# A change to a kernel

A Trainium2 kernel in Tile. Each change is traced through the code before it is run; then its result is given, and at the end why.

## The inputs

From the reference program:

~~~python
D_MODEL = 1024
BATCH = 1
SEQ = 512
DEPTH = 1
N_META = 16
ATTN_HEADS = 4
ATTN_DK = 64
ATTN_DV = 2 * ATTN_DK
ATTN_WIDTH = ATTN_HEADS * ATTN_DV
CONV_WIDTH = D_MODEL - ATTN_WIDTH
CONV_K = 3
MIX_WIDTH = ATTN_WIDTH + CONV_WIDTH
Q_COLS = ATTN_HEADS * 2 * ATTN_DK
K_COLS = Q_COLS
V_COLS = ATTN_WIDTH
IN_COLS = Q_COLS + K_COLS + V_COLS + 3 * CONV_WIDTH
Q_BLOCK = 128
REL_BUCKETS = 32
REL_MAX_DIST = 128
PEER_HEADS = 8
PEER_NKEYS = 128
PEER_N = PEER_NKEYS * PEER_NKEYS
PEER_DQ = 256
PEER_TOPK = 16
PEER_CHUNK = 256
DEEPNORM_ALPHA = (2 * DEPTH) ** 0.25
DEEPNORM_BETA = (8 * DEPTH) ** -0.25
LN_EPS = 1e-5
RMS_EPS = 1e-5
NEG_BIG = -1e30
kernel_name = "hymba_diffattn_shortconv_peer_deepnorm"
_first_inputs = setup_inputs
_narrow_inputs = setup_inputs
~~~

The reference program's inputs, by name, type and shape:

~~~text
x: float32 [1, 512, 1024]
meta_tokens: float32 [16, 1024]
ln_in_g: float32 [1024]
ln_in_b: float32 [1024]
rel_bias: float32 [32, 4]
w_in: float32 [1, 1024, 3072]
conv_w: float32 [1, 3, 512]
lambda_q1: float32 [1, 64]
lambda_k1: float32 [1, 64]
lambda_q2: float32 [1, 64]
lambda_k2: float32 [1, 64]
subln_g: float32 [1, 128]
w_out: float32 [1, 1024, 1024]
ln1_g: float32 [1, 1024]
ln1_b: float32 [1, 1024]
peer_w_q: float32 [1, 1024, 2048]
peer_sub_keys: float32 [1, 8, 2, 128, 128]
peer_u: float32 [1, 16384, 1024]
peer_v: float32 [1, 16384, 1024]
ln2_g: float32 [1, 1024]
ln2_b: float32 [1, 1024]
~~~

## The kernel

This version passes the check below.

~~~python
import math
from contextlib import ExitStack
import numpy as np
import concourse.bass as bass
import concourse.tile as tile
from concourse import mybir
F32 = mybir.dt.float32
F16 = mybir.dt.float16
I32 = mybir.dt.int32
U32 = mybir.dt.uint32
AF = mybir.ActivationFunctionType
OP = mybir.AluOpType
AX = mybir.AxisListType
P = 128
D = 1024
KT = D // P
NM = 16
T = 512
NT = T // P
L = NM + T
H = 4
DK = 64
PH = 8
NK = 128
K = 16
ALPHA = 2.0 ** 0.25
EPS = 1e-5
NEG = -1e30
LAM0 = 0.8 - 0.6 * math.exp(0.0)
WS = 256.0
GS = 64.0
RW = 655
NB = 32
DT = 3
TD = DT * P
CT = 32
TB = 16
LAG = 3
LATE = 4
GG = 4
NSP = 40
NR = 16
SIDE = 3.1
def _bcast(ap, n):
    return bass.AP(tensor=ap.tensor, offset=ap.offset, ap=[[0, P], [1, n]])
def build(tc, A, out):
    nc = tc.nc
    V, S, G, PE, SY = nc.vector, nc.scalar, nc.gpsimd, nc.tensor, nc.sync
    PSUM, DRAM = bass.MemoryType.PSUM, bass.MemoryType.DRAM
    st = ExitStack()
    per = st.enter_context(tc.tile_pool(name="per", bufs=1))
    small = st.enter_context(tc.tile_pool(name="small", bufs=4))
    dram = st.enter_context(tc.tile_pool(name="dram", bufs=1, space=DRAM))
    psA = st.enter_context(tc.tile_pool(name="psA", bufs=2, space=PSUM))
    ps_ = st.enter_context(ExitStack())
    psB = ps_.enter_context(tc.tile_pool(name="psB", bufs=6, space=PSUM))
    def bank(dt=F32):
        return psB.tile([P, 512 if dt == F32 else 1024], dt, name="b" if dt == F32 else "bh", tag="b")
    def bankA():
        return psA.tile([P, 512], F32, name="pa")
    x1 = [per.tile([P, D], F32, name=f"x1_{i}") for i in range(NT)]
    tTh = per.tile([P, KT, L], F16, name="tTh")
    tTl = per.tile([P, KT, L], F16, name="tTl")
    ident = per.tile([P, P], F16, name="ident")
    mhalf = per.tile([P, 1], F32, name="mhalf")
    V.memset(mhalf, -0.5)
    def rstd(var, n, eps, w=1):
        ve = small.tile([P, w], F32, name="ve")
        y = small.tile([P, w], F32, name="ry")
        t = small.tile([P, w], F32, name="rt")
        G.tensor_scalar(ve[:n], var, eps, None, op0=OP.add)
        G.tensor_tensor(y[:n], ve[:n], mhalf[:n].to_broadcast([n, w]), op=OP.pow)
        G.tensor_tensor(t[:n], y[:n], y[:n], op=OP.mult)
        G.tensor_tensor(t[:n], t[:n], ve[:n], op=OP.mult)
        G.tensor_scalar(t[:n], t[:n], -0.5, 1.5, op0=OP.mult, op1=OP.add)
        G.tensor_tensor(y[:n], y[:n], t[:n], op=OP.mult)
        return y
    def layer_norm(x, n, g, b, halves=None):
        stt = small.tile([P, 2, 6], F32, name="bst")
        mv = small.tile([P, 2], F32, name="bmv")
        for c in range(2):
            V.bn_stats(stt[:n, c, :], x[:n, c * 512:(c + 1) * 512])
        V.bn_aggr(mv[:n], stt[:n])
        r = rstd(mv[:n, 1:2], n, EPS)
        for c in range(2) if halves else (None,):
            cs = slice(0, D) if c is None else slice(c * 512, c * 512 + 512)
            y = x[:n, cs]
            V.scalar_tensor_tensor(y, y, mv[:n, 0:1], g[:n, cs], op0=OP.subtract, op1=OP.mult)
            V.scalar_tensor_tensor(y, y, r[:n], b[:n, cs], op0=OP.mult, op1=OP.add)
            if halves:
                halves(cs)
    def split(hi, lo, src, scale):
        S.activation(hi, src, AF.Copy, scale=scale)
        V.scalar_tensor_tensor(lo, src, scale, hi, op0=OP.mult, op1=OP.subtract)
    rw = ExitStack()
    wst = rw.enter_context(tc.tile_pool(name="wst", bufs=3, side="right"))
    def split_rows(x, n, pool):
        xh = pool.tile([P, D], F16, name="xh")
        xl = pool.tile([P, D], F16, name="xl")
        S.activation(xh[:n], x[:n], AF.Copy)
        V.tensor_tensor(xl[:n], x[:n], xh[:n], op=OP.subtract)
        return xh, xl
    def rows_to_T(xs, n, c0, dve=False):
        for s, d in zip(xs, (tTh, tTl)):
            p = bank(F16).rearrange("p (k t) -> p k t", k=KT)
            for k in range(KT):
                PE.transpose(p[:, k, :n], s[:n, k * P:(k + 1) * P], ident[:n, :n])
            (S.copy if d is tTh and not dve else V.tensor_copy)(d[:, :, c0:c0 + n], p[:, :, :n])
    def load_w(src, nb):
        wh = wst.tile([P, KT, 512], F16, name="wh")
        wl = wst.tile([P, KT, 512], F16, name="wl")
        for j in range(4):
            w = wst.tile([P, 2, 512], F32, name="w", bufs=4)
            s = slice(j * 2, j * 2 + 2)
            SY.dma_start(w, src[nb, :, s, :])
            split(wh[:, s, :], wl[:, s, :], w, WS)
        return wh, wl
    def mm3(o, lh, ll, rh, rl, nk, first=True, last=True):
        n = 0
        for k in range(nk):
            for a, b in ((lh, rh), (lh, rl), (ll, rh)):
                m = PE.matmul(o, a(k), b(k), start=first and n == 0, stop=last and n == 3 * nk - 1)
                n += 1
        return m
    def top16(o, oi, x, tmp):
        V.max(o[:, 0:8], x)
        V.max_index(oi[:, 0:8], o[:, 0:8], x)
        V.match_replace(out=tmp, in_to_replace=o[:, 0:8], in_values=x, imm_value=-3.0e38)
        V.max(o[:, 8:16], tmp)
        V.max_index(oi[:, 8:16], o[:, 8:16], tmp)
    with ExitStack() as s1:
        q = s1.enter_context(tc.tile_pool(name="q", bufs=1))
        lnv = [q.tile([P, D], F32, name=f"lnv{j}") for j in range(2)]
        xm = q.tile([NM, D], F32, name="xm", tag="gc")
        SY.dma_start(x1[0], A["x"][0:P, :])
        SY.dma_start(lnv[0], _bcast(A["ln_in_g"], D))
        SY.dma_start(lnv[1], _bcast(A["ln_in_b"], D))
        SY.dma_start(ident, A["ident"])
        SY.dma_start(x1[1], A["x"][P:2 * P, :])
        bias = [q.tile([P, L], F32, name=f"bias{h}") for h in range(H)]
        lam = q.tile([P, 1], F32, name="lam")
        ld = q.tile([P, 2], F32, name="ld")
        sg = q.tile([P, P], F32, name="sg")
        cw = q.tile([P, 4, 3], F32, name="cw")
        wk = s1.enter_context(tc.tile_pool(name="wk", bufs=2))
        lv = wk.tile([P, 4, DK], F32, name="lv", tag="y", bufs=1)
        qh = q.tile([P, H, T], F16, name="qh")
        ql = q.tile([P, H, T], F16, name="ql")
        kh = q.tile([P, H, L], F16, name="kh")
        kl = q.tile([P, H, L], F16, name="kl")
        vh = q.tile([P, NT, T], F16, name="vh")
        vl = q.tile([P, NT, T], F16, name="vl")
        vm = q.tile([P, H, 2, P], F16, name="vm")
        V.memset(vm, 0.0)
        mixh = q.tile([P, KT, T], F16, name="mixh")
        mixl = q.tile([P, KT, T], F16, name="mixl")
        gc = q.tile([P, 4, 2 + T], F32, name="gc", tag="gc")
        def projT(w, c, r0, r1):
            p = bank()
            cs = slice(c * P, (c + 1) * P)
            mm3(p[:, :r1 - r0], lambda k: w[0][:, k, cs], lambda k: w[1][:, k, cs],
                lambda k: tTh[:, k, r0:r1], lambda k: tTl[:, k, r0:r1], KT)
            return p[:, :r1 - r0]
        W = {}
        def tile_v(i):
            n = NM if i < 0 else P
            r0 = 0 if i < 0 else NM + i * P
            x = xm if i < 0 else x1[i]
            if i == 0:
                xh = wk.tile([P, D], F16, name="xh")
                xl = wk.tile([P, D], F16, name="xl")
                def half(cs):
                    S.activation(xh[:, cs], x[:, cs], AF.Copy)
                    V.tensor_tensor(xl[:, cs], x[:, cs], xh[:, cs], op=OP.subtract)
                layer_norm(x, n, *lnv, halves=half)
                rows_to_T((xh, xl), n, r0)
            else:
                layer_norm(x, n, *lnv)
                rows_to_T(split_rows(x, n, wk), n, r0)
            if "v" not in W:
                W["v"] = load_w(A["w_in"], 2)
                SY.dma_start(xm, A["meta_tokens"])
                for k in range(2, NT):
                    SY.dma_start(x1[k], A["x"][k * P:(k + 1) * P, :])
            wv = W["v"]
            a, b = tTh[:, :, r0:r0 + n], tTl[:, :, r0:r0 + n]
            if i < 0:
                a, b = (wk.tile([P, KT, P], F16, name=f"xrep{e}", tag=t) for e, t in enumerate(("xh", "xl")))
                for d, s in ((a, tTh), (b, tTl)):
                    S.copy(d.rearrange("p k (r t) -> p k r t", t=NM),
                           s[:, :, :NM].unsqueeze(2).to_broadcast([P, KT, P // NM, NM]))
            p = bank()
            mm3(p, lambda k: a[:, k, :], lambda k: b[:, k, :],
                lambda k: wv[0][:, k, :], lambda k: wv[1][:, k, :], KT)
            if i < 0:
                for m in range(2):
                    o = lambda r: vm[r, :, m, :]
                    f = lambda r: p[r].rearrange("p (h d) -> p h d", h=H)
                    r = slice(m * 64, m * 64 + 64)
                    S.activation(o(r), f(r), AF.Copy, scale=1.0 / WS)
                    r = slice(m * 64 + 32, m * 64 + 64)
                    V.scalar_tensor_tensor(o(r), f(r), 1.0 / WS, o(r), op0=OP.mult, op1=OP.subtract)
            else:
                split(vh[:, i, :], vl[:, i, :], p, 1.0 / WS)
        for i in range(NT):
            tile_v(i)
        wkk = load_w(A["w_in"], 1)
        oh = wk.tile([NB + 1, RW], F32, name="bkt", tag="lg")
        SY.dma_start(oh, A["bucket"])
        rb = wk.tile([NB + 1, H], F32, name="rb", bufs=1)
        V.memset(rb[NB:NB + 1, :], NEG)
        SY.dma_start(rb[:NB, :], A["rel_bias"])
        row = wk.tile([H, RW], F32, name="row", tag="lg")
        for c0, c1 in ((0, 512), (512, RW)):
            p = bank()
            PE.matmul(p[:H, :c1 - c0], rb, oh[:, c0:c1], start=True, stop=True)
            S.activation(row[:, c0:c1], p[:H, :c1 - c0], AF.Copy, scale=DK ** 0.5)
        drow = dram.tile([H, RW], F32, name="drow")
        scr = dram.tile([H, P, RW], F32, name="scr")
        S.dma_start(drow, row)
        dr, sk = drow[:, :], scr[:, :, :]
        G.dma_start(scr, bass.AP(tensor=dr.tensor, offset=dr.offset, ap=[[RW, H], [0, P], [1, RW]]))
        for h in range(H):
            G.dma_start(bias[h], bass.AP(tensor=sk.tensor, offset=sk.offset + h * P * RW + 127,
                                         ap=[[RW - 1, P], [1, L]]))
        for j, n in enumerate(("lambda_q1", "lambda_k1", "lambda_q2", "lambda_k2")):
            SY.dma_start(lv[:, j, :], _bcast(A[n], DK))
        SY.dma_start(sg, _bcast(A["subln_g"], P))
        SY.dma_start(cw, A["conv_w"])
        wq_ = load_w(A["w_in"], 0)
        for h in range(H):
            split(kh[:, h, NM:], kl[:, h, NM:], projT(wkk, h, NM, L), 1.0 / WS)
        tile_v(-1)
        for h in range(H):
            split(kh[:, h, :NM], kl[:, h, :NM], projT(wkk, h, 0, NM), 1.0 / WS)
        SY.dma_start(lnv[0], _bcast(A["ln1_g"], D))
        SY.dma_start(lnv[1], _bcast(A["ln1_b"], D))
        for i in range(NT):
            S.activation(x1[i], x1[i], AF.Copy, scale=ALPHA)
        for j in range(2):
            V.scalar_tensor_tensor(lv[:, 2 * j, :], lv[:, 2 * j, :], 1.0, lv[:, 2 * j + 1, :],
                                   op0=OP.mult, op1=OP.mult, accum_out=ld[:, j:j + 1])
        S.activation(ld, ld, AF.Exp)
        V.tensor_tensor(lam, ld[:, 0:1], ld[:, 1:2], op=OP.subtract)
        V.tensor_scalar(lam, lam, LAM0, None, op0=OP.add)
        V.tensor_scalar(sg, sg, 1.0 - LAM0, None, op0=OP.mult)
        for h in range(H):
            split(qh[:, h, :], ql[:, h, :], projT(wq_, h, NM, L), 1.0 / WS)
        def conv_gc(c):
            if c == 0:
                W["gc"] = load_w(A["w_in"], 4)
            S.activation(gc[:, c, :2], projT(W["gc"], c, NM - 2, NM), AF.Copy, scale=1.0 / WS)
            S.activation(gc[:, c, 2:], projT(W["gc"], c, NM, L), AF.Copy, scale=1.0 / WS)
        def conv_z(c):
            if c == 0:
                W["z"] = load_w(A["w_in"], 5)
            for s, r0, r1 in ((slice(0, 2), NM - 2, NM), (slice(2, 2 + T), NM, L)):
                V.scalar_tensor_tensor(gc[:, c, s], projT(W["z"], c, r0, r1), 1.0 / WS, gc[:, c, s],
                                       op0=OP.mult, op1=OP.mult)
        def conv_gb(c):
            if c == 0:
                W["gb"] = load_w(A["w_in"], 3)
            y = wk.tile([P, T], F32, name="y", bufs=1)
            V.tensor_scalar(y, gc[:, c, 2:], cw[:, c, 2:3], None, op0=OP.mult)
            V.scalar_tensor_tensor(y, gc[:, c, 1:1 + T], cw[:, c, 1:2], y, op0=OP.mult, op1=OP.add)
            V.scalar_tensor_tensor(y, gc[:, c, :T], cw[:, c, 0:1], y, op0=OP.mult, op1=OP.add)
            V.scalar_tensor_tensor(y, projT(W["gb"], c, NM, L), 1.0 / WS, y, op0=OP.mult, op1=OP.mult)
            S.activation(mixh[:, 4 + c, :], y, AF.Copy)
            V.tensor_tensor(mixl[:, 4 + c, :], y, mixh[:, 4 + c, :], op=OP.subtract)
        def out_proj(i, nb):
            for b in range(2):
                if ("wo", b) not in W:
                    W["wo", b] = load_w(A["w_out"], b)
            p = bank()
            w = W["wo", nb]
            ts = slice(i * P, (i + 1) * P)
            mm3(p, lambda k: mixh[:, k, ts], lambda k: mixl[:, k, ts],
                lambda k: w[0][:, k, :], lambda k: w[1][:, k, :], KT)
            c = slice(nb * 512, nb * 512 + 512)
            V.scalar_tensor_tensor(x1[i][:, c], p, 1.0 / WS, x1[i][:, c], op0=OP.mult, op1=OP.add)
            if nb == 1:
                layer_norm(x1[i], P, *lnv)
                W["x", i] = split_rows(x1[i], P, wk)
        def out_T(i):
            rows_to_T(W["x", i], P, NM + i * P, dve=i == NT - 1)
            if i:
                S.activation(x1[i], x1[i], AF.Copy, scale=ALPHA)
        pp_, pt_, o_ = {}, {}, {}
        def att_a(i, h):
            c0 = 384 - P * i
            w = NM + P * (i + 1)
            lg = wk.tile([P, 2, L], F32, name="lg")
            qs = slice(i * P, (i + 1) * P)
            nm = small.tile([P, 2], F32, name="nm")
            rs_ = [slice(m * DK, (m + 1) * DK) for m in range(2)]
            for f0 in range(0, w, 512):
                f1 = min(w, f0 + 512)
                ps = [bankA() if f0 == 0 else bank() for _ in range(2)]
                for e, (a, b) in enumerate(((qh, kh), (qh, kl), (ql, kh))):
                    for r, p in zip(rs_, ps):
                        PE.matmul(p[:, :f1 - f0], a[r, h, qs], b[r, h, f0:f1], start=e == 0, stop=e == 2)
                for m, p in enumerate(ps):
                    V.tensor_tensor_reduce(lg[:, m, f0:f1], p[:, :f1 - f0], bias[h][:, c0 + f0:c0 + f1],
                                           scale=-DK ** -0.5, scalar=nm[:, m:m + 1] if f0 else 3.0e38,
                                           op0=OP.add, op1=OP.min, accum_out=nm[:, m:m + 1])
            z = small.tile([P, 2], F32, name="z")
            for m in range(2):
                S.activation(lg[:, m, :w], lg[:, m, :w], AF.Exp, bias=nm[:, m:m + 1],
                             scale=-1.0, accum_out=z[:, m:m + 1])
            ph = wk.tile([P, 2, T], F16, name="ph", bufs=3)
            pl = wk.tile([P, 2, T], F16, name="pl")
            pm = wk.tile([P, 2, 2, 2, NM], F16, name="pm", bufs=3)
            lm = lg[:, :, :NM].unsqueeze(2).to_broadcast([P, 2, 2, NM])
            S.activation(pm[:, :, :, 0, :], lm, AF.Copy)
            V.tensor_tensor(pm[:, :, :, 1, :], lm, pm[:, :, :, 0, :], op=OP.subtract)
            S.activation(ph[:, :, :w - NM], lg[:, :, NM:w], AF.Copy)
            V.tensor_tensor(pl[:, :, :w - NM], lg[:, :, NM:w], ph[:, :, :w - NM], op=OP.subtract)
            pp_[i, h] = ph, pl, pm, z
        def att_t(i, h):
            nb = i + 1
            ph, pl, pm, z = pp_.pop((i, h))
            pT = wk.tile([P, 2, 2, NT, P], F16, name="pT")
            pTm = wk.tile([P, P], F16, name="pTm")
            for a, s in enumerate((ph, pl)):
                t = bank(F16).rearrange("p (m b t) -> p m b t", m=2, b=4)
                for m in range(2):
                    for b in range(nb):
                        PE.transpose(t[:, m, b, :], s[:, m, b * P:(b + 1) * P], ident)
                (S.copy if a == 0 else V.tensor_copy)(pT[:, a, :, :nb, :], t[:, :, :nb, :])
            tm = bank(F16)
            PE.transpose(tm[:, :P], pm.rearrange("p m r a t -> p (m r a t)"), ident)
            S.copy(pTm, tm[:, :P])
            pt_[i, h] = pT, pTm, z
        def att_b(i, h):
            nb = i + 1
            pT, pTm, z = pt_.pop((i, h))
            po = bank()
            hs = slice(h * P, (h + 1) * P)
            for m in range(2):
                o = po[:, m * P:(m + 1) * P]
                PE.matmul(o, pTm, vm[:, h, m, :], start=True, stop=False)
                mm3(o, lambda k: pT[:, 0, m, k, :], lambda k: pT[:, 1, m, k, :],
                    lambda k: vh[:, k, hs], lambda k: vl[:, k, hs], nb, first=False)
            if h == 0:
                o_[i] = (wk.tile([P, H, P], F32, name="o0"), small.tile([P, H], F32, name="ss"))
            o0, ss = o_[i]
            rz = small.tile([P, 2], F32, name="rz")
            V.reciprocal(rz, z)
            V.tensor_tensor(rz[:, 1:2], rz[:, 1:2], lam, op=OP.mult)
            o1 = wk.tile([P, P], F32, name="o1")
            S.activation(o1, po[:, P:2 * P], AF.Copy, scale=rz[:, 1:2])
            V.scalar_tensor_tensor(o0[:, h, :], po[:, :P], rz[:, 0:1], o1, op0=OP.mult, op1=OP.subtract)
            S.activation(o1, o0[:, h, :], AF.Square, scale=P ** -0.5, accum_out=ss[:, h:h + 1])
        def att_c(i):
            o0, ss = o_.pop(i)
            r = rstd(ss, P, EPS, H)
            for h in range(H):
                V.scalar_tensor_tensor(o0[:, h, :], o0[:, h, :], r[:, h:h + 1], sg, op0=OP.mult, op1=OP.mult)
            oh_ = wk.tile([P, 2, H, P], F16, name="ohl", tag="y", bufs=1)
            S.activation(oh_[:, 0], o0, AF.Copy)
            V.tensor_tensor(oh_[:, 1], o0, oh_[:, 0], op=OP.subtract)
            t = bank(F16).rearrange("p (a h t) -> p a h t", a=2, h=H)
            for a in range(2):
                for h in range(H):
                    PE.transpose(t[:, a, h, :], oh_[:, a, h, :], ident)
            S.copy(mixh[:, :H, i * P:(i + 1) * P], t[:, 0])
            V.tensor_copy(mixl[:, :H, i * P:(i + 1) * P], t[:, 1])
        units = [(i, h) for i in range(NT) for h in range(H)]
        conv = [(f, c) for f in (conv_gc, conv_z, conv_gb) for c in range(4)]
        fill = [conv[2 * n:2 * n + 2] for n in range(4)] + [[c] for c in conv[8:]]
        fill += [[(out_proj, 0, 0)], [(out_proj, 0, 1)], [(out_proj, 1, 0)],
                 [(out_proj, 1, 1), (out_T, 0)], [(out_T, 1)], [(out_proj, 2, 0)], [(out_proj, 2, 1)], []]
        wqs = {}
        att_a(*units[0])
        att_a(*units[1])
        for n, u in enumerate(units):
            if n + 2 < len(units):
                att_a(*units[n + 2])
            att_t(*u)
            for f, *args in fill[n]:
                f(*args)
            if n == 10:
                wqs[0] = load_w(A["w_q"], 0)
            att_b(*u)
            if n % H == 0 and n:
                att_c(n // H - 1)
        pq0 = [None] * 4
        def pq_mm(w, pq, r0, r1, cc=range(4)):
            for c in cc:
                if pq[c] is None:
                    pq[c] = bank()
                cs = slice(c * P, (c + 1) * P)
                mm3(pq[c][:, r0:r1], lambda k: w[0][:, k, cs], lambda k: w[1][:, k, cs],
                    lambda k: tTh[:, k, NM + r0:NM + r1], lambda k: tTl[:, k, NM + r0:NM + r1], KT)
        out_T(2)
        pq_mm(wqs[0], pq0, 0, 384, (0, 1))
        att_c(NT - 1)
        out_proj(3, 0)
        out_proj(3, 1)
        pq_mm(wqs[0], pq0, 0, 384, (2, 3))
        out_T(NT - 1)
        pq_mm(wqs[0], pq0, 384, 512)
    per2 = st.enter_context(tc.tile_pool(name="per2", bufs=1))
    iot = per2.tile([P, NK], F16, name="iot", tag="g0")
    SY.dma_start(iot, A["iota"])
    svt = per2.tile([P, NT, PH, 2, K], F32, name="svt", tag="g1")
    sv = [svt[:, i] for i in range(NT)]
    iv = [per2.tile([P, PH, 2, K], U32, name=f"iv{i}") for i in range(NT)]
    gscr = dram.tile([P, NK // GG, DT * (P // CT), GG * CT], F32, name="gscr")
    ascr = dram.tile([NK, P, TD], F32, name="ascr")
    i16 = per2.tile([P, K, K], F16, name="i16")
    SY.dma_start(i16, A["iota16"])
    idx = per2.tile([P, P], I32, name="idx")
    gat = per2.tile([P, P], F32, name="gat")
    gact = per2.tile([P, P], F32, name="gact")
    acc = per2.tile([P, D], F32, name="acc")
    up = st.enter_context(tc.tile_pool(name="up", bufs=2))
    actp = st.enter_context(tc.tile_pool(name="actp", bufs=NR))
    lastu = [None]
    apair = [None]
    UHL = {}
    def u_load(n1):
        uf = up.tile([P, KT, NK], F32, name="uf", bufs=5)
        SY.dma_start(uf, A["uT"][n1])
        uh = up.tile([P, KT, NK], F16, name="uh", bufs=3)
        ul = up.tile([P, KT, NK], F16, name="ul", bufs=3)
        split(uh, ul, uf, WS)
        UHL[n1] = uh, ul
    def u_prod(n1):
        if n1 not in UHL:
            u_load(n1)
        uh, ul = UHL.pop(n1)
        p = bankA()
        lastu[0] = mm3(p[:, :TD], lambda k: uh[:, k, :], lambda k: ul[:, k, :],
                       lambda k: tTh[:, k, NM + P:], lambda k: tTl[:, k, NM + P:], KT)
        if n1 % 2 == 0:
            apair[0] = actp.tile([P, 2, TD], F32, name="act", bufs=NR // 2)
        a = apair[0][:, n1 % 2, :]
        S.activation(a, p[:, :TD], AF.Gelu, scale=1.0 / WS)
        return a
    ACT = {}
    def u_first(n1):
        if n1 not in UHL:
            u_load(n1)
        if n1 + 1 < NSP + NR:
            u_load(n1 + 1)
        ACT[n1] = u_prod(n1)
        if n1 < NSP:
            del ACT[n1]
            if n1 % 2:
                G.dma_start(ascr[n1 - 1:n1 + 1].rearrange("n p t -> p n t"), apair[0])
    FIRST = []
    with ExitStack() as s5:
        kp = s5.enter_context(tc.tile_pool(name="kp", bufs=1, side="right"))
        keyh = kp.tile([P, PH, 2, NK], F16, name="keyh")
        keyl = kp.tile([P, PH, 2, NK], F16, name="keyl")
        for hf in range(4):
            kf = kp.tile([P, 2, 2, NK], F32, name="kf")
            SY.dma_start(kf, A["keysT"][:, 2 * hf:2 * hf + 2])
            split(keyh[:, 2 * hf:2 * hf + 2], keyl[:, 2 * hf:2 * hf + 2], kf, WS)
        def pq_head(h):
            nb, hh = divmod(h, 2)
            if hh == 0 and nb < 3:
                wqs[nb + 1] = load_w(A["w_q"], nb + 1)
            if nb == 0:
                return pq0[2 * hh:2 * hh + 2]
            pq = [None] * 4
            pq_mm(wqs[nb], pq, 0, 512, (2 * hh, 2 * hh + 1))
            return pq[2 * hh:2 * hh + 2]
        nxt = pq_head(0)
        for h in range(PH):
            pq = nxt
            pqh = kp.tile([P, 2, T], F16, name="pqh", bufs=2)
            pql = kp.tile([P, 2, T], F16, name="pql", bufs=2)
            for j in range(2):
                split(pqh[:, j, :], pql[:, j, :], pq[j], 1.0 / WS)
            if h + 1 < PH:
                nxt = pq_head(h + 1)
            todo = []
            for i in range(NT):
                ts = slice(i * P, (i + 1) * P)
                p = bankA()
                for j in range(2):
                    mm3(p[:, j * NK:(j + 1) * NK], lambda k: pqh[:, j, ts], lambda k: pql[:, j, ts],
                        lambda k: keyh[:, h, j, :], lambda k: keyl[:, h, j, :], 1)
                sc = kp.tile([P, 2, NK], F32, name="sc", bufs=8)
                S.activation(sc, p[:, :2 * NK].rearrange("p (j n) -> p j n", j=2), AF.Copy,
                             scale=1.0 / WS)
                todo.append((i, sc))
            for n, (i, sc) in enumerate(todo):
                if (h, n) in ((6, 0), (6, 3), (7, 2)):
                    u_first(len(FIRST))
                    FIRST.append(0)
                s2 = kp.tile([P, 2, NK], F32, name="s2", bufs=2)
                for j in range(2):
                    top16(sv[i][:, h, j], iv[i][:, h, j], sc[:, j], s2[:, j])
    rw.close()
    gw = st.enter_context(tc.tile_pool(name="gw", bufs=LAG))
    tk = ExitStack()
    tkp = tk.enter_context(tc.tile_pool(name="tkp", bufs=1, side="right"))
    NC_ = 80
    def finish_topk(i):
        cand = tkp.tile([P, PH, NC_], F32, name="cand")
        c2 = tkp.tile([P, PH, NC_], F32, name="c2", tag="soh")
        a_, b_ = sv[i][:, :, 0, :], sv[i][:, :, 1, :]
        V.tensor_tensor(cand[:, :, :16], a_[:, :, 0:1].to_broadcast([P, PH, 16]), b_, op=OP.add)
        V.tensor_tensor(cand[:, :, 16:72].rearrange("p h (a b) -> p h a b", a=7),
                        a_[:, :, 1:8].unsqueeze(3).to_broadcast([P, PH, 7, 8]),
                        b_[:, :, 0:8].unsqueeze(2).to_broadcast([P, PH, 7, 8]), op=OP.add)
        V.tensor_tensor(cand[:, :, 72:], a_[:, :, 8:], b_[:, :, 0:1].to_broadcast([P, PH, 8]), op=OP.add)
        sc = tkp.tile([P, PH, K], F32, name="tsc")
        ci = tkp.tile([P, PH, K], U32, name="tci")
        for h in range(PH):
            top16(sc[:, h], ci[:, h], cand[:, h], c2[:, h])
            if h % 4 == 3:
                yield 3.0
        t = [tkp.tile([P, PH, K], U32, name=f"ti{j}") for j in range(2)]
        fs = tkp.tile([P, 4, PH, K], F32, name="tf", tag="cand")
        f = [fs[:, j] for j in range(4)]
        V.tensor_scalar(t[0], ci, 3, None, op0=OP.logical_shift_right)
        V.tensor_scalar(t[1], ci, 7, None, op0=OP.bitwise_and)
        V.tensor_copy(f[0], t[0])
        V.tensor_copy(f[1], t[1])
        V.scalar_tensor_tensor(f[2], f[0], 9.0, f[1], op0=OP.is_equal, op1=OP.mult)
        V.tensor_tensor(f[1], f[1], f[2], op=OP.subtract)
        V.tensor_scalar(f[3], f[0], 1.0, 8.0, op0=OP.is_equal, op1=OP.mult)
        ab = tkp.tile([P, 2, PH, K], F16, name="ab")
        V.tensor_tensor(ab[:, 1], f[1], f[3], op=OP.add)
        V.tensor_scalar(f[0], f[0], -1.0, 0.0, op0=OP.add, op1=OP.max)
        V.tensor_tensor(ab[:, 0], f[0], f[2], op=OP.add)
        ivh = tkp.tile([P, 2, PH, K, 2], F16, name="ivh")
        for j in range(2):
            V.tensor_copy(ivh[:, j], iv[i][:, :, j, :].unsqueeze(3).to_broadcast([P, PH, K, 2]))
        yield 2.0
        sel = [tkp.tile([P, PH, K], F16, name=f"sel{j}") for j in range(2)]
        for j in range(2):
            o = tkp.tile([P, PH, K, K], F16, name="soh", tag="soh")
            V.tensor_tensor(o, ab[:, j].unsqueeze(2).to_broadcast([P, PH, K, K]),
                            i16.unsqueeze(1).to_broadcast([P, PH, K, K]), op=OP.is_equal)
            o2 = o.rearrange("p h a (m e) -> p (h a) m e", e=2)
            V.tensor_tensor(o2, o2, ivh[:, j].rearrange("p h a e -> p (h a) e").unsqueeze(2)
                            .to_broadcast([P, PH * K, K // 2, 2]), op=OP.mult)
            for m in (8, 4, 2):
                V.tensor_tensor(o[:, :, :m, :], o[:, :, :m, :], o[:, :, m:2 * m, :], op=OP.add)
            V.tensor_tensor(sel[j], o[:, :, 0, :], o[:, :, 1, :], op=OP.add)
            yield 2.6
        d = tkp.tile([P, PH, K], F32, name="td")
        V.tensor_tensor(d, sc, sc[:, :, 0:1].to_broadcast([P, PH, K]), op=OP.subtract)
        S.activation(d, d, AF.Exp)
        z = tkp.tile([P, PH], F32, name="tz")
        V.tensor_reduce(z, d, axis=AX.X, op=OP.add)
        V.reciprocal(z, z)
        V.tensor_tensor(d, d, z.unsqueeze(2).to_broadcast([P, PH, K]), op=OP.mult)
        fl = lambda x: x.rearrange("p h k -> p (h k)")
        if i == 0:
            V.tensor_copy(gat, fl(d))
            V.scalar_tensor_tensor(fl(f[0]), fl(sel[0]), float(NK), fl(sel[1]), op0=OP.mult, op1=OP.add)
            V.tensor_copy(idx, fl(f[0]))
            yield 1.2
            return
        gh = tkp.tile([P, 2, P], F16, name="gh")
        S.activation(gh[:, 0, :], fl(d), AF.Copy, scale=GS)
        V.scalar_tensor_tensor(gh[:, 1, :], fl(d), GS, gh[:, 0, :], op0=OP.mult, op1=OP.subtract)
        yield 4.2 if i == 1 else 1.2
        p = bank(F16)
        for j, s in enumerate((fl(sel[0]), fl(sel[1]), gh[:, 0, :], gh[:, 1, :])):
            with tc.issue_after(lastu[0].ins):
                PE.transpose(p[:, j * P:(j + 1) * P], s, ident)
        gT = tkp.tile([P, 4, P, 2], F16, name="gT", bufs=2)
        S.copy(gT, p[:, :4 * P].rearrange("p (a b) -> p a b", a=4).unsqueeze(3).to_broadcast([P, 4, P, 2]))
        yield 1.2
        pairs = lambda x: x.rearrange("p t (m e) -> p t m e", e=2)
        mid = lambda x: x.unsqueeze(2).to_broadcast([P, TB, NK // 2, 2])
        row = iot.unsqueeze(1).to_broadcast([P, TB, NK]).rearrange("p t (m e) -> p t m e", e=2)
        stg = None
        prev = []
        def expand(o1, rh, rl, stg, b0):
            for t0 in range(0, TB, 4):
                pg = bank()
                for tt in range(4):
                    for r, fl_ in ((rh, True), (rl, False)):
                        PE.matmul(pg[:, tt * NK:(tt + 1) * NK], r[:, t0 + tt, :], o1[:, t0 + tt, :],
                                  start=fl_, stop=not fl_)
                S.copy(stg[:, :, b0 + t0:b0 + t0 + 4].rearrange("p n t -> p t n"),
                       pg.rearrange("p (t n) -> p t n", t=4))
        def flush():
            c, b0, o1, rh, rl, stg = prev.pop(0)
            with tc.issue_after(lastu[0].ins):
                expand(o1, rh, rl, stg, b0)
            if b0 + TB == CT:
                G.dma_start(gscr[:, :, (i - 1) * (P // CT) + c, :], stg.rearrange("p (g j) t -> p g (j t)", j=GG))
        for c in range(P // CT):
            for b0 in range(0, CT, TB):
                if b0 == 0:
                    stg = tkp.tile([P, NK, CT], F32, name="stg", bufs=2)
                ts = slice(c * CT + b0, c * CT + b0 + TB)
                o1 = tkp.tile([P, TB, NK], F16, name="oh1", bufs=2)
                o2 = tkp.tile([P, TB, NK], F16, name="oh2")
                rh = tkp.tile([P, TB, NK], F16, name="rh", bufs=2)
                rl = tkp.tile([P, TB, NK], F16, name="rl", bufs=2)
                V.tensor_tensor(pairs(o2), row, mid(gT[:, 1, ts]), op=OP.is_equal)
                V.tensor_tensor(pairs(o1), row, mid(gT[:, 0, ts]), op=OP.is_equal)
                V.tensor_tensor(pairs(rh), pairs(o2), mid(gT[:, 2, ts]), op=OP.mult)
                V.tensor_tensor(pairs(rl), pairs(o2), mid(gT[:, 3, ts]), op=OP.mult)
                yield 3.2
                if len(prev) == 1:
                    flush()
                prev.append((c, b0, o1, rh, rl, stg))
        while prev:
            yield 2.5 if i < NT - 1 else 0.5
            flush()
    pend = []
    issued = [0]
    def g_issue():
        j = issued[0]
        if j == P:
            return
        issued[0] += 1
        uv = gw.tile([P, 2 * D], F32, name="grow")
        G.indirect_dma_start(out=uv, out_offset=None, in_=A["peer_uv"],
                             in_offset=bass.IndirectOffsetOnAxis(ap=idx[:, j:j + 1], axis=0))
        pend.append((j, uv))
    def g_dot():
        j, uv = pend[0]
        c = gact[:, j:j + 1]
        V.scalar_tensor_tensor(uv[:, :D], uv[:, :D], 1.0, x1[0], op0=OP.mult, op1=OP.mult, accum_out=c)
        S.activation(c, c, AF.Gelu)
        S.activation(c, c, AF.Copy, scale=gat[:, j:j + 1])
    def g_acc():
        j, uv = pend.pop(0)
        c = gact[:, j:j + 1]
        if j == 0:
            V.tensor_scalar(acc, uv[:, D:], c, None, op0=OP.mult)
        else:
            V.scalar_tensor_tensor(acc, uv[:, D:], c, acc, op0=OP.mult, op1=OP.add)
        return j == P - 1
    turn = [0]
    def g_step(mv):
        last = False
        with tc.issue_after(mv.ins):
            if turn[0] % 2 == 0:
                g_dot()
            else:
                last = g_acc()
                g_issue()
        turn[0] += 1
        return last
    def side_work():
        for i in (1, 2, 3, 0):
            yield from finish_topk(i)
    side = side_work()
    budget = 0.0
    for n1 in range(3, NSP + NR):
        u_first(n1)
        budget += SIDE
        while budget > 0:
            c = next(side, None)
            if c is None:
                break
            budget -= c
    for _ in side:
        pass
    for _ in range(LAG):
        g_issue()
    tk.close()
    ps_.close()
    psO = st.enter_context(tc.tile_pool(name="psO", bufs=1, space=PSUM))
    vp = st.enter_context(tc.tile_pool(name="vp", bufs=2, side="right"))
    po = [[psO.tile([P, 512], F32, name=f"po{i}{c}") for c in range(2)] for i in range(DT)]
    gb2 = [per2.tile([P, D], F32, name=f"ln2{j}", tag=f"g{j}") for j in range(2)]
    SY.dma_start(gb2[0], _bcast(A["ln2_g"], D))
    SY.dma_start(gb2[1], _bcast(A["ln2_b"], D))
    nsg, nrg = NSP // GG, NR // GG
    sp = list(range(nsg))
    rs = list(range(nsg, nsg + nrg))
    di = list(range(nsg + nrg, NK // GG))
    order = []
    while sp or rs or di:
        for l, n in ((rs, 1), (di, 2), (sp, 1)):
            for _ in range(n):
                if l:
                    order.append(l.pop(0))
    wgt = lambda g: 0.7 if g < nsg else 1.0 if g < nsg + nrg else 2.6
    tot = sum(wgt(g) for g in order)
    gbud = -5.0
    def finish(i):
        x = x1[i]
        bs = small.tile([P, 2, 6], F32, name="bst")
        mv = small.tile([P, 2], F32, name="bmv")
        for c in range(2):
            cs = slice(c * 512, c * 512 + 512)
            V.scalar_tensor_tensor(x[:, cs], po[i - 1][c], 1.0 / (WS * GS), x[:, cs],
                                   op0=OP.mult, op1=OP.add)
            V.bn_stats(bs[:, c, :], x[:, cs])
        V.bn_aggr(mv, bs)
        r = rstd(mv[:, 1:2], P, EPS)
        mr = small.tile([P, 1], F32, name="mr")
        V.scalar_tensor_tensor(mr, mv[:, 0:1], -1.0, r, op0=OP.mult, op1=OP.mult)
        for c in range(2):
            cs = slice(c * 512, c * 512 + 512)
            if c == 0 or i < NT - 1:
                S.activation(x[:, cs], x[:, cs], AF.Identity, bias=mr, scale=r)
            else:
                V.tensor_scalar(x[:, cs], x[:, cs], r, mr, op0=OP.mult, op1=OP.add)
        for c in (1, 0):
            cs = slice(c * 512, c * 512 + 512)
            V.tensor_tensor(x[:, cs], x[:, cs], gb2[0][:, cs], op=OP.mult)
            (V if c and i == NT - 1 else G).tensor_tensor(x[:, cs], x[:, cs], gb2[1][:, cs], op=OP.add)
            SY.dma_start(out[i * P:(i + 1) * P, cs], x[:, cs])
    seq = [g * GG + j for g in order for j in range(GG)]
    late = []
    GR, AL = {}, {}
    def load_g(gi):
        g = order[gi]
        GR[g] = vp.tile([P, DT * (P // CT), GG, CT], F32, name="gr")
        SY.dma_start(GR[g].rearrange("p c n t -> p (c n t)"), gscr[:, g].rearrange("p c m -> p (c m)"))
    def prep(k):
        n1 = seq[k]
        g, j = divmod(n1, GG)
        if n1 < NSP:
            if j % 2 == 0:
                AL[n1] = vp.tile([P, 2, TD], F32, name="aload")
                SY.dma_start(AL[n1], ascr[n1:n1 + 2].rearrange("n p t -> p n t"))
            ACT[n1] = AL[n1 - j % 2][:, j % 2, :]
        elif n1 >= NSP + NR:
            ACT[n1] = u_prod(n1)
    for n1 in [n for n in seq if n >= NSP + NR][:2]:
        u_load(n1)
    load_g(0)
    prep(0)
    for k, n1 in enumerate(seq):
        g, j = divmod(n1, GG)
        if j == 1 and k + GG < NK:
            load_g(k // GG + 1)
        if k + 1 < NK:
            prep(k + 1)
        a = ACT.pop(n1)
        vf = vp.tile([P, D], F32, name="vf", bufs=5)
        SY.dma_start(vf, A["vL"][n1])
        vh = vp.tile([P, D], F16, name="pvh", bufs=LATE)
        vl = vp.tile([P, D], F16, name="pvl", bufs=LATE)
        w = vp.tile([P, TD], F32, name="w")
        wh = vp.tile([P, TD], F16, name="wwh", bufs=LATE)
        wl = vp.tile([P, TD], F16, name="wwl", bufs=LATE)
        mv = V.tensor_tensor(w.rearrange("p (c t) -> p c t", t=CT), a.rearrange("p (c t) -> p c t", t=CT),
                             GR[g][:, :, j, :], op=OP.mult)
        S.activation(wh, w, AF.Copy)
        split(vh, vl, vf, WS)
        V.tensor_tensor(wl, w, wh, op=OP.subtract)
        if k < NK - LATE:
            for x, y, f in ((wh, vh, True), (wh, vl, False), (wl, vh, False)):
                for i in range(DT):
                    ts = slice(i * P, (i + 1) * P)
                    for c in range(2):
                        PE.matmul(po[i][c], x[:, ts], y[:, c * 512:(c + 1) * 512],
                                  start=f and k == 0, stop=False)
        else:
            late.append((wh, wl, vh, vl))
        gbud += (2 * P + 2) / (tot * GG * 0.975) * wgt(g)
        while gbud >= 1:
            gbud -= 1
            if g_step(mv):
                gbud = -1e9
                V.scalar_tensor_tensor(x1[0], x1[0], ALPHA, acc, op0=OP.mult, op1=OP.add)
                layer_norm(x1[0], P, *gb2)
                SY.dma_start(out[0:P, :], x1[0])
    for i in range(DT):
        ts = slice(i * P, (i + 1) * P)
        for c in range(2):
            for k, (wh, wl, vh, vl) in enumerate(late):
                for x, y, l in ((wh, vh, False), (wh, vl, False), (wl, vh, True)):
                    PE.matmul(po[i][c], x[:, ts], y[:, c * 512:(c + 1) * 512],
                              start=False, stop=l and k == len(late) - 1)
        finish(i + 1)
    assert gbud < -1e6
    st.close()
def layout(inp):
    f = lambda n: np.asarray(inp[n])
    a = {}
    a["x"] = f("x")[0]
    a["meta_tokens"] = f("meta_tokens")
    for n in ("ln_in_g", "ln_in_b", "rel_bias"):
        a[n] = f(n)
    for n in ("ln1_g", "ln1_b", "ln2_g", "ln2_b", "subln_g", "lambda_q1", "lambda_k1",
              "lambda_q2", "lambda_k2"):
        a[n] = f(n)[0]
    blk = lambda w: w.reshape(KT, P, -1, 512).transpose(2, 1, 0, 3)
    a["w_in"] = blk(f("w_in")[0])
    a["w_out"] = blk(f("w_out")[0])
    a["conv_w"] = f("conv_w")[0].reshape(3, 4, P).transpose(2, 1, 0)
    a["w_q"] = blk(f("peer_w_q")[0])
    a["keysT"] = f("peer_sub_keys")[0].transpose(3, 0, 1, 2)
    u, v = f("peer_u")[0], f("peer_v")[0]
    a["peer_uv"] = np.concatenate([u, v], axis=1)
    a["uT"] = u.reshape(NK, NK, KT, P).transpose(0, 3, 2, 1)
    a["vL"] = v.reshape(NK, NK, D)
    a["iota"] = np.broadcast_to(np.arange(NK, dtype=np.float16), (P, NK))
    a["iota16"] = np.broadcast_to(np.arange(K, dtype=np.float16)[:, None], (P, K, K))
    a["ident"] = np.eye(P, dtype=np.float16)
    d = 527 - np.arange(RW)
    n = np.maximum(d, 0)
    lg = 16 + (np.log(np.maximum(n, 1).astype(np.float32) / np.float32(16))
               / np.float32(math.log(8)) * np.float32(16)).astype(np.int32)
    bk = np.where(n < 16, n, np.minimum(lg, NB - 1))
    oh = np.zeros((NB + 1, RW), np.float32)
    oh[bk, np.arange(RW)] = d >= 0
    oh[NB] = d < 0
    a["bucket"] = oh
    return {k: np.ascontiguousarray(v) for k, v in a.items()}
def kernel(**inputs):
    import concourse.bacc as _bacc
    from concourse.bass_utils import run_bass_kernel_spmd as _run
    nc = _bacc.Bacc("TRN2", target_bir_lowering=False, num_devices=1)
    arrays = layout(inputs)
    aps = {k: nc.dram_tensor(k, a.shape, mybir.dt.from_np(a.dtype), kind="ExternalInput").ap()
           for k, a in arrays.items()}
    out = nc.dram_tensor("out_0_dram", (T, D), F32, kind="ExternalOutput").ap()
    with tile.TileContext(nc) as tc:
        build(tc, aps, out)
    r = _run(nc, [arrays], core_ids=[0])
    return r.results[0]["out_0_dram"].reshape(1, T, D)
~~~

## The check

Each version is built for the chip and then run in the instruction-level simulator with its race detector on. The run must end, and the outputs must be finite and agree with the reference within bounds. A version can fail by a data race, a semaphore race, a deadlock, NaN or inf, wrong values, a read of memory that it has not written, or a refusal by the build. The simulator fills memory that was never written with NaN and refuses most reads of bytes that still belong to an earlier tile. Tile gives a tile its slot at its first write; tiles of one tag take their slots in the order in which the code first writes them, while other ready work may be reordered; a deadlock over slots is found when the kernel is built. The race detector takes semaphore waits and drains, with what follows from them, as order. Queue order serves between TensorE's matmuls and transposes, except in the row-tile case below; on another engine it does not order a compute instruction's write after an earlier compute instruction's read, whatever the distance. It also counts as data races, when nothing orders them, two engines on one PSUM bank and 32-partition quadrant, reads included; two matmuls from different row tiles of one tiling mode into one bank and quadrant; and two Pool instructions in which different Q7 cores both read or both write the same 16 partitions, the cores being counted from each operand's start partition. A wait on an engine's compute instruction covers its earlier compute instructions. Most reads of SBUF or PSUM bytes last written under another tensor's name are refused, padding included.

## Change 1, to the kernel above

~~~diff
--- before.py
+++ after.py
@@ -394,11 +394,13 @@
                     lambda k: tTh[:, k, NM + r0:NM + r1], lambda k: tTl[:, k, NM + r0:NM + r1], KT)
         out_T(2)
         pq_mm(wqs[0], pq0, 0, 384, (0, 1))
-        att_c(NT - 1)
-        out_proj(3, 0)
-        out_proj(3, 1)
+        with tc.high_priority():
+            att_c(NT - 1)
+            out_proj(3, 0)
+            out_proj(3, 1)
         pq_mm(wqs[0], pq0, 0, 384, (2, 3))
-        out_T(NT - 1)
+        with tc.high_priority():
+            out_T(NT - 1)
         pq_mm(wqs[0], pq0, 384, 512)
     per2 = st.enter_context(tc.tile_pool(name="per2", bufs=1))
     iot = per2.tile([P, NK], F16, name="iot", tag="g0")
@@ -674,7 +676,7 @@
     sp = list(range(nsg))
     rs = list(range(nsg, nsg + nrg))
     di = list(range(nsg + nrg, NK // GG))
-    order = []
+    order = [di.pop(0)]
     while sp or rs or di:
         for l, n in ((rs, 1), (di, 2), (sp, 1)):
             for _ in range(n):
~~~

### Trace

1. The diff, hunk by hunk.
 - Hunk 1 wraps `att_c(NT - 1)`, `out_proj(3, 0)`, `out_proj(3, 1)` and later `out_T(NT - 1)` in `tc.high_priority()`. It touches psB tag "b" (6 banks), `mixh`/`mixl`, `x1[3]`, `tTh`/`tTl` and `pq0`. Statement order in the code is unchanged.
 - Hunk 2 seeds `order` with `di.pop(0)`. It touches `seq`, the `GR` loads, `ACT`, the actp tag "act" (8 slots), the vp tags and the `start` flag at k = 0.

2. Hunk 1, banks. Does raised priority change who holds the six "b" slots? First writes in code order: pq0[0] and pq0[1], the `att_c` bank, two `out_proj` banks, pq0[2] and pq0[3], then two `rows_to_T` banks. The pq0 banks account for four; the other two slots rotate through short-lived tiles whose readers are copies and adds. Tiles of one tag keep code order for their first writes, so priority cannot let a later tile take an earlier one's slot. No cycle is visible here.

3. Hunk 1, data. `out_proj(3, ·)` reads mix columns 384..511, written by `att_c(3)`. `pq_mm(..., 384, 512)` reads `tTh` columns 400..527, written by `out_T(3)`. These are tracked tile accesses, so Tile sets the waits whatever the priority. The body of `tc.high_priority` is not printed; nothing printed turns it into a reordering of dependent accesses. Closed as far as the lines go.

4. Hunk 2, the list. `nsg = 40 // 4 = 10` and `nrg = 16 // 4 = 4`, so sp = 0..9, rs = 10..13, di = 14..31. Old order: 10, 14, 15, 0, 11, 16, 17, 1, ... New order: 14, 10, 15, 16, 0, 11, 17, 18, 1, ... Both have 32 distinct groups. `seq` now begins 56, 57, 58, 59, 40, 41, 42, 43, 60. `tot` is unchanged, so the final `gbud` supply is about 258/0.975 − 5 = 259.6, above the 256 steps needed. The `start=f and k == 0` flag still falls on the first matmul into each `po` bank. `[n for n in seq if n >= 56][:2]` is still 56 and 57, so the preloads match.

5. Hunk 2, the act slots. `apair[0] = actp.tile([P, 2, TD], F32, name="act", bufs=NR // 2)` gives 8 slots of one pair each. `u_first` runs n1 = 0..55. Pairs below 40 are released after `G.dma_start(ascr[...])`. Pairs (40,41), (42,43), ..., (54,55) are eight tiles kept in `ACT`, with no spill. On entering the last phase all eight slots are occupied, and each frees only after its readers, the `w` multiplies in the `seq` loop.

6. Old order by hand. k = 0..3 consumes 40..43. `prep(4)`, called at k = 3, is `u_prod(56)`: its new pair takes the slot of (40,41), whose last reader was traced at k = 1. `prep(6)` takes the slot of (42,43), last read at k = 3. (60,61) at k = 8 reuses a slot freed later still by (56,57) after k = 5. The old order supplies a freed slot before each need.

7. New order by hand. `prep(0)` is now `ACT[56] = u_prod(56)`. Since 56 is even it opens a ninth pair; its first write is `S.activation(a, p[:, :TD], AF.Gelu, ...)`. The slot sought belongs to one of the eight live pairs; the earliest to go, (40,41), is read by the multiplies at k = 4 and k = 5.

8. Could the scheduler run the k = 4 multiply early, since reordering of ready work is allowed? Its output is `w = vp.tile([P, TD], F32, name="w")`, a tag with two slots whose tiles are first written in code order. The `w` of k = 4 must follow the `w` of k = 0, and that one reads `a`, the activation of 56. So: w(4) waits on w(0); w(0) waits on act(56); act(56) waits for the slot of (40,41); that slot waits on w(4) and w(5). The cycle is closed. The same holds for any of the other seven pairs, all read at k ≥ 4.

9. Does a DMA or another reader free an act slot instead? The spill is guarded by `if n1 < NSP`, so pairs from 40 up have no other exit. Group loads `gr` and `aload` do not touch actp. No schedule breaks the cycle.

10. Weighing. Hunk 1 shows no fault in the printed lines. Hunk 2 asks for a ninth act pair before any of eight is consumed, which is certain on every schedule and met while Tile allocates slots, ahead of any value being computed. The forecast is a deadlock over the "act" slots, found at the build.

Verdict before the run: it deadlocks (chance of passing: 3 in 100).

### Result

The version deadlocked.

~~~text
DeadlockException: Deadlock detected!
Tile grow_8062 (needed by I-8065, InstDMACopy from kernel.py::622) is waiting for a slot of tag 'grow' (without tag= or offset=, a tile's tag is its name) of pool 'gw' (bufs=3); all of that tag's slots are held by grow_7804, grow_7808, grow_7812.
Tile gr_8150 (needed by I-8151, InstDMACopy from kernel.py::718) is waiting for a slot of tag 'gr' (without tag= or offset=, a tile's tag is its name) of pool 'vp' (bufs=2); all of that tag's slots are held by gr_7846, gr_7931.
Tile pvh_8114 (needed by I-8121, InstActivation from kernel.py::93) is waiting for a slot of tag 'pvh' (without tag= or offset=, a tile's tag is its name) of pool 'vp' (bufs=4); all of that tag's slots are held by pvh_7903, pvh_7968, pvh_8030, pvh_8071.
Tile vf_8396 (needed by I-8397, InstDMACopy from kernel.py::741) is waiting for a slot of tag 'vf' (without tag= or offset=, a tile's tag is its name) of pool 'vp' (bufs=5); all of that tag's slots are held by vf_8112, vf_8152, vf_8185, vf_8253, vf_8318.
Tile aload_9687 (needed by I-9688, InstDMACopy from kernel.py::725) is waiting for a slot of tag 'aload' (without tag= or offset=, a tile's tag is its name) of pool 'vp' (bufs=2); all of that tag's slots are held by aload_8812, aload_8892.
Tile act_7873 (needed by I-7874, InstActivation from kernel.py::441) is waiting for a slot of tag 'act' (without tag= or offset=, a tile's tag is its name) of pool 'actp' (bufs=8); all of that tag's slots are held by act_6905, act_7068, act_7231, act_7453, act_7555, act_7646, act_7711, act_7776.
Tile pa_7939 (needed by I-7940, InstMatmult from kernel.py::122) is waiting for a slot of tag 'pa' (without tag= or offset=, a tile's tag is its name) of pool 'psA' (bufs=2); all of that tag's slots are held by pa_7848, pa_7875.
[cut]
~~~

## Trying a fix

Steps 7 and 8 found it: `act_7873` is the ninth pair sought while eight, `act_6905` to `act_7776`, hold every slot. A repair must free a slot before group 14. Spilling group 10 keeps SBUF use unchanged; a ninth slot's 3072 bytes would overfill the `tkp` phase.

~~~diff
--- before.py
+++ after.py
@@ -39,6 +39,6 @@
 LATE = 4
 GG = 4
-NSP = 40
-NR = 16
+NSP = 44
+NR = 12
 SIDE = 3.1
 def _bcast(ap, n):
@@ -437,5 +437,5 @@
                        lambda k: tTh[:, k, NM + P:], lambda k: tTl[:, k, NM + P:], KT)
         if n1 % 2 == 0:
-            apair[0] = actp.tile([P, 2, TD], F32, name="act", bufs=NR // 2)
+            apair[0] = actp.tile([P, 2, TD], F32, name="act", bufs=8)
         a = apair[0][:, n1 % 2, :]
         S.activation(a, p[:, :TD], AF.Gelu, scale=1.0 / WS)
~~~

Pairs (44,45) to (54,55) keep six of eight slots, so (56,57) and (58,59) start without waiting on a resident pair. Group 14 stays first, and 11 + 3 + 18 groups still make 32. Pairs (40,41) and (42,43) now go through `ascr`, whose shape covers them. SBUF totals stay the same and the `gbud` supply is still about 259.6. The remaining risk is a race that the deadlock hid, perhaps from the raised priorities. Chance of passing: 88 in 100.

The patched version passed the check.

The run confirms that eight slots suffice once group 10 is spilled; the patched version was not run on a chip. The patch cures the fault and gives up four resident activations, which now pass through `ascr`. "A repair must free a slot before group 14" is too strong: a ninth slot paid for elsewhere, likely by `uf` at `bufs=4`, is another place, not run. Neither hunk was tested alone.

## Why change 1 failed

Tiles of one tag are first written in code order, as the statement of the check says. Tag `w` therefore holds a later multiply behind the first one, so no resident pair can be consumed early to free a slot. In the passing kernel group 10 came first, and 40 to 43 were consumed before a new pair needed their slots.

On a chip. The build stops while the instructions are being ordered, so no program exists and nothing reaches a chip.

The trace in hindsight. Steps 5, 7 and 8 decided it, and the message and the passing run bear them out. Recounted: for the failing version, nsg = 10, nrg = 4, both orders, the budget of 259.6 against 256 steps, and columns 384..511 and 400..527 all hold.

Step 3 rested on the unprinted body of `tc.high_priority`. The patched version keeps those blocks and passed, so that doubt is settled for this check.

To carry over. When a consumption order is changed so that freshly produced tiles come before ones already resident, count the tag's slots against the resident tiles at the first new production, and check whether a later consumer can run early or is held, by the first-write order of another tag as here or by any other dependency.
